# A change to a kernel

A Trainium2 kernel in raw Bass. Each change is traced through the code before it is run; then its result is given, and at the end why.

## The inputs

From the reference program:

~~~python
D_MODEL = 1024
BATCH = 1
SEQ = 1024
DEPTH = 1
GRID_W = 64
CTX_LEN = 256
D_MIX = D_MODEL
D_MLSTM = D_MIX // 2
D_CONV = D_MIX - D_MLSTM
M_HEADS = 4
V_DIM = D_MLSTM // M_HEADS
QK_DIM = V_DIM // 2
D_QK = M_HEADS * QK_DIM
N_GATES = 4 * M_HEADS
CHUNK = 128
CONV_WIDTH = 31
N_EXPERTS = 64
TOP_K = 8
D_EXPERT = D_MODEL // 4
D_SHARED = D_EXPERT
ROUTE_SCALE = 2.5
EXPERT_BLOCK = 128
EPS = 1e-6
IN_SPLITS = (D_QK, 2 * D_QK, 2 * D_QK + D_MLSTM, 2 * D_QK + 2 * D_MLSTM,
             2 * D_QK + 2 * D_MLSTM + N_GATES, 2 * D_QK + 2 * D_MLSTM + N_GATES + D_CONV)
D_IN = 2 * D_QK + 2 * D_MLSTM + N_GATES + 2 * D_CONV
CHUNK_2 = 64
LEFT_CHUNKS = 8
BAND = LEFT_CHUNKS + 1
ATTN_HEADS = 8
HEAD_DIM = 64
D_ATTN = ATTN_HEADS * HEAD_DIM
MAX_REL = 256
REL_FUTURE = CHUNK_2 - 1
N_REL = REL_FUTURE + MAX_REL + 1
D_SSM = D_MODEL // 2
SSM_GROUP = 16
SSM_GROUPS = D_SSM // SSM_GROUP
SSM_STATE = 64
STEP_MIN = 0.001
STEP_MAX = 0.1
N_BRANCH = 2
N_GROUPS = 4
TOP_K_2 = 2
def setup_inputs(seed=0):
    out = dict(first_inputs(seed))
    for name, value in second_inputs(seed + 1).items():
        if name != "x":
            out[name + "_2"] = value
    return out
def setup_inputs(seed=0):
    import zlib
    import numpy as np
    out = dict(_drawn_inputs(seed))
    spreads = {}
    factors = {'conv_ln_b': 2.819,
     'mix_norm_gain_2': 3.657,
     'b_gate_2': 8.0,
     'q_gain_2': 8.0,
     'k_gain_2': 5.985,
     'rel_bias_2': 5.44,
     'ssm_lambda_re_2': 64.0,
     'ssm_log_step_2': 18.887,
     'ssm_b_re_2': 31.728,
     'ssm_b_im_2': 24.624,
     'ssm_c_re_2': 28.848,
     'ssm_c_im_2': 24.952,
     'b_glu_2': 23.275,
     'group_bias_2': 46.705,
     'expert_bias_2': 33.413,
     'ssm_lambda_im_2': 6.289,
     'ffn_norm_gain_2': 4.721}
    for name, (base, spread) in spreads.items():
        noise = np.random.default_rng([zlib.crc32(name.encode()), seed]).standard_normal(out[name].shape)
        drawn = base * np.exp(spread * noise) if base else spread * noise
        out[name] = jnp.asarray(drawn.astype(out[name].dtype))
    for name, factor in factors.items():
        out[name] = (out[name] * factor).astype(out[name].dtype)
    return out
~~~

## The kernel

This version passes the check below. Parts that the changes do not touch are left out, as marked.

~~~python
import math
from contextlib import ExitStack
import concourse.bass as bass
from concourse import mybir
F32 = mybir.dt.float32
F32R = mybir.dt.float32r
I32 = mybir.dt.int32
ACT = mybir.ActivationFunctionType
ALU = mybir.AluOpType
AX_X = mybir.AxisListType.X
P = 128
D = 1024
KD = D // P
T = 1024
NT = T // P
CTX = 256
NC = CTX // P
EPS = 1e-6
NEG = -1.0e30
H1, DK, DV = 4, 64, 128
D_QK, D_V = H1 * DK, H1 * DV
C_QK, C_V, C_O, C_GT = 0, 2 * D_QK, 2 * D_QK + D_V, 2 * D_QK + 2 * D_V
N_GT = 4 * H1
C_GA = C_GT + N_GT
D_CONV = 512
C_GB = C_GA + D_CONV
KC = D_CONV // P
TAPS = 31
GRID = 64
ROWS = T // GRID
PAD = TAPS // 2
STEPS = NC + NT
# ... lines 33 to 35 left out
class Chain:
    def __init__(self, nc, name):
        self.sem, self.n = nc.alloc_semaphore(name), 0
    def then(self, ins):
        self.n += 1
        return ins.then_inc(self.sem, 1)
    def wait(self, eng):
        eng.wait_ge(self.sem, self.n)
# ... lines 44 to 48 left out
def setup(nc, A, out):
    s = State()
    s.nc, s.A, s.out = nc, A, out
    sb = lambda name, shape, dt=F32: nc.alloc_sbuf_tensor(name, shape, dt)
    s.psum = nc.alloc_psum_tensor("psum", [P, 8 * 512], F32)
    s.bank = [s.psum[:, i * 512:(i + 1) * 512] for i in range(8)]
    s.ident = sb("ident", [P, P])
    s.ones = sb("ones", [P, P])
# ... lines 57 to 65 left out
    with nc.sbuf_tensor("x_cut", [P, NT, D], F32) as s.x_cut:
        pass
    s.x = sb("x", [P, NT, D])
    with nc.sbuf_tensor("hT_cut", [P, KD, T], F32) as s.hT_cut:
        pass
    s.hT = sb("hT", [P, KD, T])
    s.x_sums = sb("x_sums", [P, NT])
    s.act_c = Chain(nc, "act_own")
# ... lines 74 to 80 left out
def sem(s, name):
    s.sems.append(s.nc.alloc_semaphore(name))
    return s.sems[-1]
# ... lines 84 to 89 left out
def stage_condition(s):
    nc, A = s.nc, s.A
    with nc.sbuf_tensor("v1", [P, P], F32) as v1, nc.sbuf_tensor("v2", [18, P], F32) as v2, \
            nc.sbuf_tensor("v3", [TAPS * KC, P], F32) as v3, \
            nc.sbuf_tensor("wada", [P, 2, KD, D], F32) as wada, \
            nc.sbuf_tensor("ada_rows", [66, D], F32) as rows:
# ... lines 96 to 106 left out
        with nc.Block() as block:
# ... lines 108 to 156 left out
            def _(act):
# ... lines 158 to 180 left out
                act.activation(section(rows, 1), section(s.psum, 1)[:, 4 * 512:6 * 512], ACT.Copy).then_inc(rows_moved, 1)
# ... lines 182 to 199 left out
class LaterSections:
    TILES, KH = 8, KD // 2
    def __init__(self, s, at, slots, products, part, gain_row):
        self.s, self.at, self.slots, self.products, self.part, self.gain_row = s, at, slots, products, part, gain_row
        self.product_ready, self.added = sem(s, "ada_product_ready"), sem(s, "ada_added")
# ... lines 205 to 207 left out
    def load(self, pool):
        A, s = self.s.A, self.s
        src = A["w_ada"][0].rearrange("(h k p) n -> h p k n", p=P, h=2)
        for h in range(2):
            c0 = (2 + 3 * h) * D
            pool.dma_start(s.gpost[:, h, :], A["b_ada"][0:1, c0:c0 + D].to_broadcast([P, D])).then_inc(self.rows_in, 16)
        n_gain = 0
        for q in range(2 * self.TILES):
# ... lines 216 to 221 left out
            if kh == 0 and (2 + j // 2) % 3 == 2:
# ... lines 223 to 225 left out
                pool.dma_start(self.gain_row[:, j % 2, :], A[name][0:1, (j % 2) * 512:(j % 2) * 512 + 512].to_broadcast([P, 512])).then_inc(self.gain_in[j % 2], 16)
# ... lines 227 to 229 left out
    def multiply(self, act, q):
# ... lines 231 to 233 left out
        for k in range(self.KH):
            n = self.KH * q + k
            if n >= 2:
                act.wait_ge(self.added, n - 1)
            act.activation(self.products[:, n % 2, :], self.slots[q % 2][:, k, :], ACT.Copy,
                           scale=s.cond[:, kh * self.KH + k, 0:1]).then_inc(self.product_ready, 1)
        act.wait_ge(self.product_ready, self.KH * (q + 1))
        act.sem_inc(self.ada_used, 1)
    def add(self, pool, q):
# ... lines 243 to 246 left out
        for k in range(self.KH):
            n = self.KH * q + k
            pool.wait_ge(self.product_ready, n + 1)
            if kh == 0 and k == 0:
                pool.tensor_copy(to, self.products[:, n % 2, :]).then_inc(self.added, 1)
            else:
                pool.wait_ge(self.added, n)
                pool.tensor_tensor(to, to, self.products[:, n % 2, :], ALU.add).then_inc(self.added, 1)
    def tensor(self, pe, j, bank):
        s = self.s
        pe.wait_ge(self.added, 2 * self.KH * (j + 1))
# ... lines 258 to 262 left out
    def finish(self, dve, j, bank):
# ... lines 264 to 278 left out
        dve.sem_inc(self.finished, 1)
def stage_norm(s, name, src, n_tiles, dst, gain, shift, loaded=None, rows_to=None, sums=None, keep=None, also=None):
    nc = s.nc
    G = min(4, n_tiles)
    with nc.sbuf_tensor(f"{name}_sq", [P, 2, D], F32) as sq, \
            nc.sbuf_tensor(f"{name}_xn", [P, n_tiles, D], F32) as xn, \
            nc.sbuf_tensor(f"{name}_ss", [P, n_tiles], F32) as ss, \
            nc.sbuf_tensor(f"{name}_rs", [P, n_tiles], F32) as rs:
        summed, inverted, rooted = sem(s, f"{name}_summed"), sem(s, f"{name}_inverted"), sem(s, f"{name}_rooted")
        normed, turned, moved_a, moved_v = (sem(s, f"{name}_{x}") for x in ("normed", "turned", "moved_a", "moved_v"))
        with nc.Block() as block:
# ... lines 290 to 321 left out
            def _(dve):
# ... lines 323 to 338 left out
                for i in range(0, KD * n_tiles // G, 2):
# ... lines 340 to 342 left out
                    if shift:
                        dve.tensor_scalar(to, of, gain(k), shift(k), ALU.mult, ALU.add).then_inc(moved_v, 1)
                    else:
                        dve.tensor_scalar(to, of, gain(k), None, ALU.mult).then_inc(moved_v, 1)
            @block.tensor
            def _(pe):
                for i in range(KD * n_tiles // G):
# ... lines 350 to 352 left out
                    if i >= 8:
                        pe.wait_ge((moved_v, moved_a)[i % 2], (i - 8) // 2 + 1)
# ... lines 355 to 358 left out
def project_plan():
    gab = lambda m, between=(): [("gb", m, 0), ("ga", m, 0), *between, ("gb", m, 1), ("ga", m, 1)]
    last = [entry for i, part in enumerate((("gb", 3, 0), ("ga", 3, 0), ("gb", 3, 1), ("ga", 3, 1))) for entry in (part, ("gate", i, 0))]
    v = lambda t0, t1: [(kind, t, 0) for t in range(t0, t1) for kind in ("v", "gt")]
    qk = [("qk", m, n) for n in range(3) for m in range(4) if n < 2 or m >= 2]
    plan = gab(0) + [None]
# ... lines 365 to 371 stand in the diff
    nc, A = s.nc, s.A
    plan = project_plan()
    by_act = ("kt", "gb")
    place = []
    count = {True: 0, False: 0}
# ... lines 377 to 393 stand in the diff
                nc.sbuf_tensor("ada_gain", [P, 2, 512], F32) as gain_row:
            at = [i for i, entry in enumerate(plan) if entry[0] == "ada"]
            slots = [s.x[:, t:t + 2, :].rearrange("p t (a n) -> p (t a) n", n=512) for t in (2, 4)]
            later = LaterSections(s, at, slots, s.x[:, 6, :].rearrange("p (a n) -> p a n", n=512), part, gain_row)
            later.tile_done = tile_done
            parts_at = {at[j] - lead: 2 * j + kh for j in range(len(at)) for kh, lead in ((0, 2), (1, 1))}
            @block.sync
# ... lines 401 to 407 stand in the diff
                weights.load(sp, 1, C_V, "v")
                sp.wait_ge(tile_done, gated[3] + 1)
                weights.load_gates(sp, 1)
                sp.wait_ge(tile_done, last_of["v"] + 1)
                weights.load(sp, 1, C_O, "o")
            @block.tensor
            def _(pe):
                for i, (kind, a, n) in enumerate(plan):
# ... lines 416 to 422 stand in the diff
                    if kind == "ada":
# ... lines 424 to 430 stand in the diff
                            last = pe.matmul(bank[:, 0:N_GT if kind == "gt" else 512], h[:, k], w[:, k],
                                             start=(k == 0), stop=(k == KD - 1))
                    elif kind == "kt":
                        if i == first["kt"]:
                            pe.wait_ge(moved_v, place[last_of["qk"]])
                        for m in range(2):
                            last = pe.transpose(bank[:, m * P:(m + 1) * P], s.qkT[:, 2 + m, a * P:(a + 1) * P], s.ident[:, :])
                    else:
                        width = CTX if n == 2 else 512
                        h = s.hcT if n == 2 else s.hT[:, :, n * 512:(n + 1) * 512]
                        if kind == "qk":
# ... lines 442 to 449 left out
            def _(dve):
                dve.wait_ge(biases_in, 64)
# ... lines 452 to 454 left out
                def taps(count):
                    nonlocal taps_done
                    for _ in range(min(count, TAPS * (n_sig // 2) - taps_done)):
# ... lines 458 to 460 left out
                        if tap == 0:
                            dve.wait_ge(moved_v, place[gated[2 * m + 1]])
# ... lines 463 to 467 left out
                for i, (kind, a, n) in enumerate(plan):
                    taps({"kt": 1, "gt": 1, "ada": 0, "gate": 0}.get(kind, 4))
# ... lines 470 to 473 left out
                    if kind == "ada":
                        later.finish(dve, a, bank)
                        dve.sem_inc(moved_v, 1)
                        continue
                    if kind == "gate":
                        gates.vector(dve, a, bank)
                        c.wait(dve)
                        dve.sem_inc(moved_v, 1)
                        continue
                    if kind == "qk":
                        width = CTX if n == 2 else 512
                        bias = s.vec[:, VEC["b_qk"] + a:VEC["b_qk"] + a + 1]
                        moved = dve.tensor_scalar(s.qkT[:, a, n * 512:n * 512 + width], bank[:, 0:width], bias,
                                                  DK ** -0.5 if a >= 2 else 1.0, ALU.add, ALU.mult)
                    elif kind == "v":
                        moved = dve.tensor_tensor(s.v_aug[:, a, :, 0:DV], bank[:, :].rearrange("p (h v) -> p h v", h=H1),
# ... lines 490 to 503 stand in the diff
                        taps(TAPS)
                        dve.wait_ge(sig_ready, n_sig + 1)
                        bias = s.vec[:, VEC["b_gab"] + a:VEC["b_gab"] + a + 1]
                        to = s.upad[:, n * ROWS // 2:(n + 1) * ROWS // 2, PAD:PAD + GRID]
                        moved = dve.scalar_tensor_tensor(to, bank[:, :].rearrange("p (r w) -> p r w", w=GRID), bias,
# ... lines 509 to 511 left out
                    moved.then_inc(moved_v, 1)
                    if i == last_of["gt"]:
                        dve.wait_ge(moved_v, place[i])
# ... lines 515 to 518 left out
            def _(act):
                n_sig = 0
                for i, (kind, a, n) in enumerate(plan):
                    if i in parts_at:
                        later.multiply(act, parts_at[i])
                    if i == last_of["gt"]:
# ... lines 525 to 533 stand in the diff
                    act.wait_ge(tile_done, i + 1)
                    if kind == "kt":
                        act.activation(s.k_tok[:, a, :], bank[:, 0:2 * P], ACT.Copy).then_inc(moved_a, 1)
                    else:
                        if n_sig >= 2:
                            act.wait_ge(moved_v, place[gated[n_sig - 2]])
                        bias = s.vec[:, VEC["b_gab"] + 4 + a:VEC["b_gab"] + 5 + a]
                        act.activation(sig[:, n_sig % 2, :], bank[:, :], ACT.Sigmoid, bias=bias).then_inc(moved_a, 1)
                        act.wait_ge(moved_a, place[i])
                        act.sem_inc(sig_ready, 1)
                        n_sig += 1
            @block.gpsimd
            def _(pool):
                c = s.pool_c
                c.then(pool.memset(s.v_aug[:, :, :, DV:DV + 1], 1.0))
                pool.memset(s.upad[:, :, :], 0.0).then_inc(pads_set, 1)
# ... lines 550 to 555 left out
class Gates:
# ... lines 557 to 567 left out
    def logs(self, dve):
# ... lines 569 to 574 left out
        c.wait(dve)
# ... lines 576 to 610 left out
    def vector(self, dve, step, bank):
# ... lines 612 to 622 left out
        elif step == 2:
# ... lines 624 to 637 left out
            c.wait(dve)
            dve.sem_inc(self.mt_ready, 1)
        else:
            c.link(dve, dve.tensor_copy(s.NMT[:, :], bank[0:NCOL, 0:P]))
class MixerWeights:
    AT = 196576
    def __init__(self, s):
        self.ring = s.nc.alloc_sbuf_tensor_at("w_ring", [P, 2, KD, 512], F32, offset=self.AT)
        self.w_in = s.A["w_in"][0].rearrange("(k p) n -> p k n", p=P)
        self.ready = {k: sem(s, f"w_{k}_in") for k in ("qk", "v", "gt", "o", "gab0", "gab1")}
    def load(self, sp, slot, c0, name, to=0, n=512):
        for k in range(0, KD, 4):
            sp.dma_start(self.ring[:, slot, k:k + 4, to:to + n], self.w_in[:, k:k + 4, c0:c0 + n]).then_inc(self.ready[name], 16)
# ... lines 651 to 660 left out
    s.mixer_weights = MixerWeights(s)
def mixer_inputs(s):
    nc = s.nc
    sb = lambda name, shape: s.mixer.enter_context(nc.sbuf_tensor(name, shape, F32))
    stage_norm(s, "norm_c", s.ctx_tok, NC, s.hcT, lambda k: s.mod[:, 1, k, 1:2], lambda k: s.mod[:, 0, k, 1:2], s.ctx_in, also=s.mixer_weights.load_first)
    stage_norm(s, "norm_x", s.x, NT, s.hT, lambda k: s.mod[:, 1, k, 0:1], lambda k: s.mod[:, 0, k, 0:1], s.x_in)
    s.gates = sb("gates", [P, STEPS, N_GT])
    s.qkT = sb("qkT", [P, 4, T + CTX])
    s.k_tok = sb("k_tok", [P, STEPS, D_QK])
    s.v_aug = sb("v_aug", [P, STEPS, H1, DV + 1])
    s.sig_o = s.x[:, NT // 2:NT, :].rearrange("p t (a n) -> p (t a) n", a=2)
    s.upad, s.y = sb("upad", [P, ROWS, GRID + 2 * PAD]), sb("conv_y", [P, KC, T])
    s.E, s.EM, s.MX, s.EI, s.EN, s.WS, s.EA = (sb(n, [P, STEPS, 2, H1]) for n in ("E", "EM", "MX", "EI", "EN", "WS", "EA"))
# ... lines 674 to 679 stand in the diff
    pairs = [(j, d, k) for j in range(STEPS) for d in range(2) for k in range(H1 // 2)]
    P0 = NC * H1
    PS = (STEPS - 1) * H1
    NV = len(pairs) - P0
    W = DV + 1
    s.h = s.x[:, 0:NT // 2, :].rearrange("p t (a n) -> p (t a) n", a=2)
# ... lines 686 to 692 stand in the diff
    lanes = lambda i: slice(i * DK, (i + 1) * DK)
    with ExitStack() as stack:
        sb = lambda n, shape: stack.enter_context(nc.sbuf_tensor(n, shape, F32))
        neg_mask, decay, pt = sb("neg_mask", [P, 2, P]), sb("decay", [P, 2, H1, P]), sb("pt", [P, 2, 2, P])
        wv, state, inter, hsum = (sb(n, [P, 2, 2, W]) for n in ("wv", "c_state", "inter", "hsum"))
        dn, EA2 = sb("dn", [P, 2, 2, 2]), sb("EA2", [P, STEPS, 2, H1 // 2])
        of_head, of_group, group_of = sb("of_head", [NCOL, H1]), sb("of_group", [NCOL, 2 * STEPS]), sb("group_of", [NCOL, 2 * STEPS])
        NM_high, NM_low = (sb(f"NM_{n}", [NCOL, P]) for n in ("high", "low"))
        NM4 = [sb(f"NM4_{n}", [NCOL, H1, P]) for n in ("high", "low")]
        R = lambda ap: ap.bitcast(F32R)
        masks_set, maxima_set, maxima_done, masked, exp_ready = (sem(s, f"m_{x}") for x in ("masks_set", "maxima_set", "maxima_done", "masked", "exp_ready"))
        scores_done, pt_ready, wv_ready, local_done, state_moved = (sem(s, f"m_{x}") for x in ("scores_done", "pt_ready", "wv_ready", "local_done", "state_moved"))
# ... lines 705 to 710 stand in the diff
        with nc.Block() as block:
            @block.gpsimd
            def _(pool):
                c = s.pool_c
                for p, (j, d, k) in enumerate(pairs[:PS]):
# ... lines 716 to 723 left out
                    for i in range(2):
                        h = 2 * k + i
                        pool.tensor_scalar(wv[:, p % 2, i, :], s.v_aug[:, tile_of(j, d), h, :], s.WS[:, j, d, h:h + 1],
                                           None, ALU.mult).then_inc(wv_ready, 1)
            @block.tensor
            def _(pe):
                def maxima(g):
                    for i in range(2):
# ... lines 732 to 744 stand in the diff
                        last.then_inc(mean_done, 1)
                for p, (j, d, k) in enumerate(pairs):
                    v = p - P0
                    if v in (-4, -3):
                        n = v + 4
                        for m in range(KC):
                            pe.wait_ge(squared, n * KC + m + 1)
                            last = pe.matmul(s.bank[4 + n][:, :], s.ones[:, :], sqy[:, m, n * N:(n + 1) * N], start=(m == 0), stop=(m == KC - 1))
                        last.then_inc(var_done, 1)
                    if v == 0:
                        pe.wait_ge(centred, 2 * KC)
                    if v == 1:
# ... lines 757 to 764 stand in the diff
                            pe.wait_ge(combined, v - 1)
                        pe.wait_ge(state_moved, p - H1 + 1)
                        for i in range(2):
# ... lines 768 to 779 stand in the diff
                    if p < PS:
                        pe.wait_ge(wv_ready, 2 * (p + 1))
                        if p >= 1:
# ... lines 783 to 791 stand in the diff
                    j, d, _ = pairs[P0 + 2 * g]
                    act.wait_ge(masked, g + 1)
                    for h in range(H1):
                        one = decay[:, g % 2, h, :]
# ... lines 796 to 807 stand in the diff
                    if v >= 2:
                        act.wait_ge(combined, v - 1)
                    for i in range(2):
                        h = 2 * k + i
                        act.activation(inter[:, v % 2, i, :], s.bank[out_banks(v) + i][:, 256:256 + W], ACT.Copy,
# ... lines 813 to 815 left out
                    for t, h in ended[2 * r:2 * r + 2]:
                        act.wait_ge(state_moved, H1 * j)
                        s.act_c.wait(act)
                        square(t, h)
# ... lines 820 to 825 stand in the diff
                        s.act_c.wait(act)
                        square(t, h)
                s.act_c.wait(act)
            @block.vector
            def _(dve):
                c = s.dve_c
                heads = lambda i: s.EA[lanes(i), :, :, :].rearrange("p j d (k i) -> p (j d k) i", i=2)[:, :, i]
                unit = s.ident[0:NCOL, 0:NCOL]
                c.then(dve.memset(state[:, :, :, :], 0.0))
                for i in range(2):
                    c.then(dve.tensor_copy(EA2[lanes(i), :, :, :].rearrange("p j d k -> p (j d k)"), heads(i)))
# ... lines 837 to 844 left out
                c.wait(dve)
                dve.sem_inc(maxima_set, 1)
# ... lines 847 to 851 left out
                def mask(g):
# ... lines 853 to 855 left out
                    dve.wait_ge(maxima_done, g + 1)
                    dve.tensor_tensor(decay[:, g % 2, :, :], s.bank[6].rearrange("p (h n) -> p h n", h=H1),
                                      neg_mask[:, d:d + 1, :].to_broadcast([P, H1, P]), ALU.add).then_inc(masked, 1)
# ... lines 859 to 868 stand in the diff
                    if v % 2 == 1 and 0 <= v + 1 < NV:
                        mask((v + 1) // 2)
                    if 0 <= v + 1 < NV:
                        weights(v + 1)
                    if v >= 0:
                        dve.wait_ge(inter_ready, 2 * (v + 1))
                        H, D2 = hsum[:, v % 2, :, :], dn[:, v % 2, :, :]
                        dve.tensor_tensor(H, both(out_banks(v))[:, :, 0:W], inter[:, v % 2, :, :], ALU.add).then_inc(combined, 1)
# ... lines 877 to 881 left out
                        t = tile_of(j, d)
                        first = j < (bwd_tile(t) if not d else t + NC)
                        for i in range(2):
                            h = 2 * k + i
                            to = s.h[:, t, h * DV:(h + 1) * DV]
                            if first:
                                c.then(dve.tensor_scalar(to, H[:, i, 0:DV], D2[:, i, 1:2], None, ALU.mult))
                            else:
                                c.then(dve.scalar_tensor_tensor(to, H[:, i, 0:DV], D2[:, i, 1:2], to, ALU.mult, ALU.add))
# ... lines 891 to 897 stand in the diff
                        dve.wait_ge(var_done, n + 1)
                        dve.tensor_scalar(s.rstd_y[:, n * N:(n + 1) * N], s.bank[4 + n][:, :], 1.0 / D_CONV, EPS,
                                          ALU.mult, ALU.add).then_inc(var_read, 1)
                    if INVERT <= v < INVERT + 2 * KC:
                        dve.wait_ge(var_read, 2)
                        dve.reciprocal(piece(v - INVERT), piece(v - INVERT)).then_inc(y_inv, 1)
                    if SCALE <= v < SCALE + 2 * KC:
# ... lines 905 to 908 left out
                c.wait(dve)
                dve.sem_inc(out_done, 1)
                dve.wait_ge(y_done, 2 * KC)
def stage_mix(s):
# ... lines 913 to 918 stand in the diff
    with nc.Block() as block:
        @block.tensor
        def _(pe):
            for u in range(NU):
                pe.wait_ge(h_ready, 2 * H1 * (u + 1))
                if u >= 2:
                    pe.wait_ge(moved_v, 2 * (u - 1))
# ... lines 926 to 932 left out
        def _(dve):
            c = s.dve_c
            hs = s.hs[:, :]
            def move(u):
                dve.wait_ge(turned, 2 * u + 1)
                for k in range(2):
                    dve.tensor_scalar(to_hT(u, k), half(u, k), gain(k), None, ALU.mult).then_inc(moved_v, 1)
            c.link(dve, dve.tensor_scalar(hs, hs, 1.0 / DV, EPS, ALU.mult, ALU.add))
# ... lines 941 to 946 stand in the diff
                                             s.sig_o[:, t, cols], ALU.mult, ALU.mult).then_inc(h_ready, 1)
                if t >= 3 and t % 2 == 1:
                    move(t // 2 - 1)
            move(NU - 1)
        @block.scalar
# ... lines 952 to 957 stand in the diff
                    g, b = VEC["conv_ln_g"] + m, VEC["conv_ln_b"] + m
                    s.act_c.then(act.activation(s.hT[:, KD // 2 + m, n * N:(n + 1) * N], s.y[:, m, n * N:(n + 1) * N], ACT.Silu,
                                                scale=s.vec[:, g:g + 1], bias=s.vec[:, b:b + 1]))
                act.wait_ge(turned, 2 * u + 2)
                for k in range(2, H1):
                    act.activation(to_hT(u, k), half(u, k), ACT.Copy, scale=gain(k)).then_inc(moved_a, 1)
class Post:
    def __init__(self, s, name, y, post, stack, loaded=None, x_back=None):
# ... lines 966 to 968 left out
        self.ss = stack.enter_context(s.nc.sbuf_tensor(f"{name}_pss", [P, NT], F32))
        self.summed, self.inverted, self.rooted, self.scaled, self.x_summed = (
            sem(s, f"{name}_p_{x}") for x in ("summed", "inverted", "rooted", "scaled", "x_summed"))
        self.added = [sem(s, f"{name}_p_added_{x}") for x in ("v", "p")]
# ... lines 973 to 977 left out
    def sum_x(self, act, t):
        act.wait_ge(self.added[t % 2], t // 2 + 1)
# ... lines 980 to 982 left out
    def add(self, eng, t):
# ... lines 984 to 989 left out
        eng.tensor_tensor(x, x, self.y[:, t % self.slots, :], ALU.add).then_inc(self.added[t % 2], 1)
# ... lines 991 to 1003 left out
class OutNorm:
    LAG = 2
    def __init__(self, s, name, stack, src_T, src_low, w_src, x_src, gain, shift, rows_to, keep, router, src_high=None, post=None, bias_src=None, y=None):
# ... lines 1007 to 1010 left out
        sb = lambda n, shape, dt=F32: stack.enter_context(nc.sbuf_tensor(f"{name}_{n}", shape, dt))
        with nc.sbuf_tensor(f"{name}_w_low", [P, KD, D], F32) as self.w_low:
# ... lines 1013 to 1025 left out
        self.b_in, self.x_in, self.w_cut, self.w_ready, self.src_cut = (new(x) for x in ("b_in", "x_in", "w_cut", "w_ready", "src_cut"))
        self.src_ready = [new(f"src_ready_{x}") for x in ("v", "p")]
        self.spread, self.gain_set, self.shift_set = (new(x) for x in ("spread", "gain_set", "shift_set"))
        self.done, self.moved, self.y_summed, self.y_inverted, self.y_rooted, self.y_scaled = (
            new(x) for x in ("done", "moved", "y_summed", "y_inverted", "y_rooted", "y_scaled"))
        self.added = [new(f"added_{x}") for x in ("v", "p")]
# ... lines 1032 to 1039 left out
    def wait_x(self, eng, t):
        if self.post is None:
            eng.wait_ge(self.moved, 2 * (t + 1))
        else:
            eng.wait_ge(self.added[t % 2], t // 2 + 1)
# ... lines 1045 to 1047 left out
    def sync(self, sp):
# ... lines 1049 to 1052 left out
        if self.bias_src is not None:
            sp.dma_start(self.b[:, :], self.bias_src.to_broadcast([P, D])).then_inc(self.b_in, 16)
# ... lines 1055 to 1099 left out
    def tensor(self, pe):
# ... lines 1101 to 1114 left out
        for t in range(2, NT + self.LAG + 1):
            if t < NT:
                for i in (2 * t, 2 * t + 1):
                    pe.wait_ge(self.moved, i - 3)
# ... lines 1119 to 1123 left out
    def scalar(self, act):
        s, R = self.s, self.R
        act.wait_ge(self.spread, len(self.columns))
        if self.shift:
            act.activation(self.whole(self.shift_row[:, :]), self.split(s.psum[:, 3072:4096]), ACT.Copy).then_inc(self.shift_set, 1)
        for k in range(KD):
            act.activation(R(self.src_high[:, k, :]), self.src_T[:, k, :], ACT.Copy).then_inc(self.src_cut, 1)
            if k % 2 == 1:
                act.wait_ge(self.w_in[k // 2], 16)
                act.activation(R(self.w_high[:, k - 1:k + 1, :]), self.w[:, k - 1:k + 1, :], ACT.Copy).then_inc(self.w_cut, 1)
        def sum_y(t):
            act.wait_ge(self.moved, 2 * (t + 1))
# ... lines 1136 to 1148 left out
        def move(t):
            for h in range(2):
                act.wait_ge(self.turned, 2 * t + h + 1)
                act.activation(s.hT[:, 4 * h:4 * h + 4, t * P:(t + 1) * P], s.bank[4 + h].rearrange("p (k q) -> p k q", k=4), ACT.Copy).then_inc(self.turned_moved, 1)
# ... lines 1153 to 1312 left out
        sb = lambda n, shape: stack.enter_context(self.s.nc.sbuf_tensor(n, shape, F32))
# ... lines 1314 to 1318 left out
        A = self.s.A
# ... lines 1320 to 1347 left out
        c.then(dve.match_replace(out=self.rest[:, t, :], in_to_replace=self.top[:, t, :], in_values=self.biased[:, t, :], imm_value=NEG))
# ... lines 1349 to 1368 left out
def stage_dispatch(s, mo, gate, mask, start, idx, row_w, side=None):
    nc = s.nc
    E, K, NB, name = mo.E, mo.K, mo.NB, mo.name
    with nc.sbuf_tensor(f"{name}_key", [P, NT, E], F32) as key, nc.sbuf_tensor(f"{name}_blocks", [P, E], F32) as blocks, \
            nc.sbuf_tensor(f"{name}_before", [P, NT + 1, E], F32) as before, nc.sbuf_tensor(f"{name}_ends", [P, E + 1], F32) as ends, \
            nc.sbuf_tensor(f"{name}_base", [P, E], F32) as base, nc.sbuf_tensor(f"{name}_keys", [P, NT, 8], F32) as keys, \
            nc.sbuf_tensor(f"{name}_dest", [P, NT, K], I32) as dest, nc.sbuf_tensor(f"{name}_pair", [P, NT, K, 3], F32) as pair, \
            nc.sbuf_tensor(f"{name}_hit", [P, E], F32) as hit, nc.sbuf_tensor(f"{name}_tok_i", [P, NT], I32) as tok_i, \
            nc.sbuf_tensor(f"{name}_empty_i", [P, P], I32) as empty_i, nc.sbuf_tensor(f"{name}_empty", [P, P, 3], F32) as empty, \
            nc.sbuf_tensor(f"{name}_back", [P, P, 3], F32) as back:
# ... lines 1379 to 1462 left out
def stage_experts(s, mo, start, idx, row_w):
# ... lines 1464 to 1467 left out
    with ExitStack() as stack:
        sb = lambda n, shape, dt=F32: stack.enter_context(nc.sbuf_tensor(f"{name}_{n}", shape, dt))
# ... lines 1470 to 1483 left out
        added = sem(s, f"{name}_added")
# ... lines 1485 to 1699 left out
        self.w_in, self.gu_done, self.silu_ready, self.hid_ready, self.down_done, self.moved = (
            sem(s, f"sh_{x}") for x in ("w_in", "gu_done", "silu_ready", "hid_ready", "down_done", "moved"))
# ... lines 1702 to 1706 left out
        A = self.s.A
# ... lines 1708 to 1759 left out
    nc, A = s.nc, s.A
# ... lines 1761 to 1811 left out
GRP, SG, SP_ = 32, 16, 64
GG = GRP // 2
# ... lines 1814 to 1847 left out
class SsmParameters:
# ... lines 1849 to 1851 left out
        sb = lambda name, shape: stack.enter_context(s.nc.sbuf_tensor(name, shape, F32))
# ... lines 1853 to 1871 left out
        self.ins, self.b_in, self.c_in, self.inputs_ready = (sem(s, f"s_{x}") for x in ("ins", "b_in", "c_in", "inputs_ready"))
# ... lines 1873 to 1896 left out
    def tables(self, pool, tmp):
# ... lines 1898 to 1900 left out
        for d in range(L2 + 1):
            pr, pi = wide(self.PW[:, 0, d, :], SG), wide(self.PW[:, 1, d, :], SG)
            cr, ci = self.CT[:, 0], self.CT[:, 1]
            t0, t1 = part(0, GG, SG), part(1, GG, SG)
# ... lines 1905 to 1919 left out
        A = self.s.A
# ... lines 1921 to 2023 left out
def stage_qkv(s, qT, kT, v_tok, q_tok, k_tok, bias, ssm):
    nc, A = s.nc, s.A
    w_src = A["w_in_2"][0].rearrange("(k p) n -> p k n", p=P)
    toks = (q_tok, k_tok, v_tok)
    with nc.sbuf_tensor("w2_ring", [P, 2, KD, 512], F32) as ring, nc.sbuf_tensor("qk_ss", [P, 2, NT * H2], F32) as ss:
        w_ready = [sem(s, f"a_w{i}") for i in range(3)]
        done, copied_v, copied_a, squared, inverted, rooted = (sem(s, f"a_{x}") for x in ("done", "copied_v", "copied_a", "squared", "inverted", "rooted"))
        normed, turned, moved_v, moved_a = (sem(s, f"a_{x}") for x in ("normed", "turned", "moved_v", "moved_a"))
# ... lines 2032 to 2128 left out
class Attention:
# ... lines 2130 to 2132 left out
        sb = lambda name, shape: stack.enter_context(s.nc.sbuf_tensor(name, shape, F32))
# ... lines 2134 to 2138 left out
        self.turned_a, self.turned_v, self.moved_a, self.moved_v = (sem(s, f"t_{x}") for x in ("turned_a", "turned_v", "moved_a", "moved_v"))
# ... lines 2140 to 2148 left out
    def score(self, pe, p):
# ... lines 2150 to 2153 left out
        for a in range(0, n, 512):
            w = min(512, n - a)
            for h in range(2):
                lanes = slice(h * HD, h * HD + HD)
# ... lines 2158 to 2310 left out
def attention2(s, yT, ssm):
    nc = s.nc
    s.gain_q_set = sem(s, "gain_q_set")
    with ExitStack() as ctx:
        sb = lambda name, shape: ctx.enter_context(nc.sbuf_tensor(name, shape, F32))
# ... lines 2316 to 2318 left out
        k_tok = s.x[:, NT // 2:NT, :].rearrange("p t (a n) -> p (t a) n", a=2)
# ... lines 2320 to 2328 left out
def stage_ssm(s, t, yT):
    nc, A = s.nc, s.A
# ... lines 2331 to 2359 left out
    with nc.Block() as block:
# ... lines 2361 to 2391 left out
        def _(pe):
            for i in range(0, GRP // 2, 4):
                for a in range(4):
                    for two in range(2):
                        x = i + a + two * GG
                        g = bank_group(x)
                        lanes = slice(two * SP_, two * SP_ + SP_)
# ... lines 2399 to 2440 left out
            def outputs(m):
                pe.wait_ge(within_moved, m + 5)
                pe.wait_ge(sp_ready, m // 2 + 1)
                for a in range(4):
                    for r in range(2):
                        for two in range(2):
                            x = 4 * m + a + two * GG
                            g = bank_group(x)
                            lanes = slice(two * SP_, two * SP_ + SP_)
# ... lines 2450 to 2568 left out
        sb = lambda name, shape: ctx.enter_context(nc.sbuf_tensor(name, shape, F32))
# ... lines 2570 to 2574 left out
def stage_branches(s, yaT, ysT, mT):
    nc, A = s.nc, s.A
    with nc.sbuf_tensor("h_high", [P, KD, T], F32) as h_high, nc.sbuf_tensor("gw_high", [P, 2, KD, 2, P], F32) as w_high, \
            nc.sbuf_tensor("wb_ring", [P, 2, KD, P], F32) as wb, \
            nc.sbuf_tensor("branch_sig", [P, 2, 2, 512], F32) as sig, nc.sbuf_tensor("branch_tmp", [P, 2, 512], F32) as tmp:
# ... lines 2580 to 2671 left out
        sb = lambda n, shape: stack.enter_context(self.s.nc.sbuf_tensor(n, shape, F32))
# ... lines 2673 to 2678 left out
        A, w, b, NL, w_in = self.s.A, self.w, self.b, self.NL, self.w_in
# ... lines 2680 to 2748 left out
    nc, A = s.nc, s.A
# ... lines 2750 to 2764 left out
def block2(s):
    nc, A = s.nc, s.A
# ... lines 2767 to 2769 left out
    with ExitStack() as merged:
# ... lines 2771 to 2775 left out
        with nc.sbuf_tensor("mT_cut", [P, KD, T], F32) as mT_cut:
# ... lines 2777 to 2808 left out
~~~

## The check

Each version is built for the chip and then run in the instruction-level simulator with its race detector on. The run must end, and the outputs must be finite and agree with the reference within bounds. A version can fail by a data race, a semaphore race, a deadlock, NaN or inf, wrong values, a read of memory that it has not written, or a refusal by the build. The simulator fills memory that was never written with NaN and refuses most reads of bytes that still belong to an earlier tile.

## Change 1, to the kernel above

~~~diff
--- before.py
+++ after.py
@@ -365,7 +365,7 @@
     for i in range(0, 8, 2):
         plan += qk[i:i + 2] + [None]
     plan += qk[8:] + gab(1, [None]) + v(0, 1) + [None] + v(1, 3) + [None] + v(3, STEPS // 2) + gab(2) + v(STEPS // 2, STEPS) + last
-    plan += [("o", t, 0) for t in range(NT)] + [("kt", t, 0) for t in range(STEPS)]
+    plan += [("kt", t, 0) for t in range(STEPS)]
     places = [i for i, entry in enumerate(plan) if entry is None]
     return [entry or ("ada", places.index(i), 0) for i, entry in enumerate(plan)]
 def stage_project(s):
@@ -377,17 +377,17 @@
     for kind, _, _ in plan:
         count[kind in by_act] += 1
         place.append(count[kind in by_act])
-    first = {kind: min(i for i, p in enumerate(plan) if p[0] == kind) for kind in ("qk", "v", "kt", "gt", "o", "ga", "gb")}
-    last_of = {kind: max(i for i, p in enumerate(plan) if p[0] == kind) for kind in ("qk", "v", "kt", "gt", "o", "ga", "gb")}
+    first = {kind: min(i for i, p in enumerate(plan) if p[0] == kind) for kind in ("qk", "v", "kt", "gt", "ga", "gb")}
+    last_of = {kind: max(i for i, p in enumerate(plan) if p[0] == kind) for kind in ("qk", "v", "kt", "gt", "ga", "gb")}
     gated = [i for i, entry in enumerate(plan) if entry[0] == "ga"]
     with nc.sbuf_tensor("b_gt", [P, 2, N_GT], F32) as b_gt:
         weights, ring, w_ready = s.mixer_weights, s.mixer_weights.ring, s.mixer_weights.ready
         w_in = A["w_in"][0].rearrange("(k p) n -> p k n", p=P)
         biases_in = sem(s, "biases_in")
         tile_done, moved_v, moved_a = sem(s, "proj_tile_done"), sem(s, "proj_moved_v"), sem(s, "proj_moved_a")
-        o_added, sig_ready, pads_set = sem(s, "o_added"), sem(s, "sig_ready"), sem(s, "pads_set")
+        sig_ready, pads_set = sem(s, "sig_ready"), sem(s, "pads_set")
         gates = Gates(s)
-        b_v, b_o = s.x[:, 0, 0:512], s.x[:, 0, 512:1024]
+        b_v = s.x[:, 0, 0:512]
         sig = s.x[:, 1, :].rearrange("p (b n) -> p b n", b=2)
         with nc.Block() as block, nc.sbuf_tensor("w_gt", [P, KD, N_GT], F32) as w_gt, \
                 nc.sbuf_tensor("ada_part", [P, 2, 512], F32) as part, \
@@ -401,7 +401,7 @@
             def _(sp):
                 sp.dma_start(w_gt[:, :, :], w_in[:, :, C_GT:C_GT + N_GT]).then_inc(w_ready["gt"], 16)
                 sp.dma_start(b_v, A["b_in"][0:1, C_V:C_V + 512].to_broadcast([P, 512])).then_inc(biases_in, 16)
-                sp.dma_start(b_o, A["b_in"][0:1, C_O:C_O + 512].to_broadcast([P, 512])).then_inc(biases_in, 16)
+                sp.dma_start(s.b_o[:, :], A["b_in"][0:1, C_O:C_O + 512]).then_inc(biases_in, 16)
                 sp.dma_start(b_gt[:, 0, :], A["b_in"][0:1, C_GT:C_GT + N_GT].to_broadcast([P, N_GT])).then_inc(biases_in, 16)
                 sp.dma_start(b_gt[:, 1, :], A["b_gate"].rearrange("a b h -> a (b h)").to_broadcast([P, N_GT])).then_inc(biases_in, 16)
                 sp.wait_ge(tile_done, last_of["qk"] + 1)
@@ -416,7 +416,7 @@
                     bank = s.bank[i % 8]
                     if i >= 8:
                         pe.wait_ge(moved_a if plan[i - 8][0] in by_act else moved_v, place[i - 8])
-                    if kind in ("qk", "v", "gt", "o") and i == first[kind]:
+                    if kind in ("qk", "v", "gt") and i == first[kind]:
                         pe.wait_ge(w_ready[kind], 16 if kind == "gt" else 32)
                     if (kind, n) == ("gb", 0) and a in (0, 2):
                         pe.wait_ge(w_ready[f"gab{a // 2}"], 64)
@@ -424,7 +424,7 @@
                         last = later.tensor(pe, a, bank)
                     elif kind == "gate":
                         last = gates.tensor(pe, a, bank)
-                    elif kind in ("v", "gt", "o"):
+                    elif kind in ("v", "gt"):
                         h = s.hcT[:, :, (a - NT) * P:(a - NT + 1) * P] if a >= NT else s.hT[:, :, a * P:(a + 1) * P]
                         w = w_gt[:, :, :] if kind == "gt" else ring[:, 1]
                         for k in range(KD):
@@ -490,14 +490,6 @@
                                                   b_v.rearrange("p (h v) -> p h v", h=H1), ALU.add)
                     elif kind == "gt":
                         moved = dve.tensor_tensor(s.gates[:, a, :], bank[:, 0:N_GT], b_gt[:, 0, :], ALU.add)
-                    elif kind == "o":
-                        if i == first["o"]:
-                            dve.wait_ge(later.added, 2 * later.KH * later.TILES)
-                        c.then(dve.tensor_tensor(s.sig_o[:, a, :], bank[:, :], b_o, ALU.add))
-                        c.wait(dve)
-                        moved = dve.sem_inc(moved_v, 1)
-                        dve.sem_inc(o_added, 1)
-                        continue
                     else:
                         if n_sig == 0:
                             dve.wait_ge(pads_set, 1)
@@ -525,9 +517,6 @@
                         gates.scalar_logs(act)
                     if (kind, a) == ("gate", 3):
                         gates.scalar_exps(act)
-                    if kind == "o":
-                        act.wait_ge(o_added, a + 1)
-                        s.act_c.then(act.activation(s.sig_o[:, a, :], s.sig_o[:, a, :], ACT.Sigmoid))
                     if kind not in by_act:
                         continue
                     bank = s.bank[i % 8]
@@ -674,6 +663,7 @@
     s.M = sb("M", [P, STEPS + 1, 2, H1])
     s.NMT = sb("NMT", [NCOL, P])
     s.hs = sb("hs", [P, NT * H1])
+    s.b_o = sb("b_o", [1, 512])
     stage_project(s)
 def stage_mlstm(s):
     nc = s.nc
@@ -686,7 +676,9 @@
     tile_of = lambda j, d: bwd_tile(j) if d else fwd_tile(j)
     finished = lambda j: [t for t in range(NT) if max(t + NC, STEPS - 1 - t) == j]
     N, INVERT, SCALE = 512, 0, 2 * KC + 4
-    sqy = s.hT[:, 0:KC, :]
+    sqy = s.x[:, NT // 2:NT, :]
+    w_o = s.mixer_weights.ring[:, 1]
+    local = s.bank[1][:, 0:W]
     s.rstd_y = s.hcT.rearrange("p k c -> p (k c)")[:, 1024:1024 + T]
     halves = [(n, m) for n in range(2) for m in range(KC)]
     piece = lambda i: s.rstd_y[:, i * P:(i + 1) * P]
@@ -705,6 +697,7 @@
         num_done, inter_ready, combined = (sem(s, f"m_{x}") for x in ("num_done", "inter_ready", "combined"))
         mean_done, centred, squared, var_done, var_read = (sem(s, f"y_{x}") for x in ("mean_done", "centred", "squared", "var_done", "var_read"))
         y_inv, y_root, y_done, out_done = (sem(s, f"y_{x}") for x in ("inv", "root", "done", "out_done"))
+        o_done, o_moved = sem(s, "m_o_done"), sem(s, "m_o_moved")
         sq = sb("m_sq", [P, P])
         both = lambda first: s.psum[:, first * 512:(first + 2) * 512].rearrange("p (i n) -> p i n", i=2)
         out_banks = lambda v: 2 + 2 * (v % 2)
@@ -732,13 +725,24 @@
                         last = pe.matmul(s.bank[6].rearrange("p (h n) -> p h n", h=H1), R(group_of[:, NC * 2 + g:NC * 2 + g + 1]).to_broadcast([NCOL, P]),
                                          R(NM4[i][:, :, :]), start=(i == 0), stop=(i == 1))
                     last.then_inc(maxima_done, 1)
-                def scores(v):
+                def scores(v, i):
                     j, d, k = pairs[P0 + v]
                     t0 = tile_of(j, d) * P
-                    for i in range(2):
-                        last = pe.matmul(s.bank[i][:, 0:P], s.qkT[lanes(i), 2 + k, t0:t0 + P], s.qkT[lanes(i), k, t0:t0 + P],
-                                         start=True, stop=True)
-                    last.then_inc(scores_done, 1)
+                    if i == 1:
+                        pe.wait_ge(scores_done, 2 * v + 1)
+                    pe.matmul(s.bank[0][:, i * P:(i + 1) * P], s.qkT[lanes(i), 2 + k, t0:t0 + P], s.qkT[lanes(i), k, t0:t0 + P],
+                              start=True, stop=True).then_inc(scores_done, 1)
+                def gate_product(i):
+                    t, k = divmod(i, KD)
+                    if k == 0:
+                        if t == 0:
+                            pe.wait_ge(s.mixer_weights.ready["o"], 32)
+                        else:
+                            pe.wait_ge(o_moved, t)
+                        pe.matmul(s.bank[7][:, :], s.ones[0:1, :], s.b_o[:, :], start=True, stop=False)
+                    last = pe.matmul(s.bank[7][:, :], s.hT[:, k, t * P:(t + 1) * P], w_o[:, k], start=False, stop=(k == KD - 1))
+                    if k == KD - 1:
+                        last.then_inc(o_done, 1)
                 for n, m in halves:
                     last = pe.matmul(s.bank[2 + n][:, :], s.ones[:, :], s.y[:, m, n * N:(n + 1) * N], start=(m == 0), stop=(m == KC - 1))
                     if m == KC - 1:
@@ -757,8 +761,9 @@
                         pe.wait_ge(var_read, 2)
                     if v == -1:
                         pe.wait_ge(maxima_set, 1)
+                        scores(0, 0)
                         maxima(0)
-                        scores(0)
+                        scores(0, 1)
                     if v >= 0:
                         t0, bank = tile_of(j, d) * P, out_banks(v)
                         if v >= 2:
@@ -768,12 +773,13 @@
                             pe.matmul(s.bank[bank + i][:, 256:256 + W], s.qkT[lanes(i), k, t0:t0 + P], state[lanes(i), d, k, :],
                                       start=True, stop=True)
                         pe.wait_ge(pt_ready, v + 1)
-                        if v + 1 < NV:
-                            scores(v + 1)
                         for i in range(2):
+                            if v + 1 < NV:
+                                scores(v + 1, i)
                             last = pe.matmul(s.bank[bank + i][:, 0:W], pt[:, v % 2, i, :], s.v_aug[:, tile_of(j, d), 2 * k + i, :],
                                              start=True, stop=True)
                         last.then_inc(num_done, 1)
+                        gate_product(2 * v)
                         if v % 2 == 0 and v + 2 < NV:
                             pe.wait_ge(masked, v // 2 + 1)
                             maxima(v // 2 + 1)
@@ -783,9 +789,11 @@
                             pe.wait_ge(state_moved, p)
                         for i in range(2):
                             h = 2 * k + i
-                            last = pe.matmul(s.bank[7][lanes(i), 0:W], s.k_tok[:, tile_of(j, d), h * DK:(h + 1) * DK],
+                            last = pe.matmul(local[lanes(i), :], s.k_tok[:, tile_of(j, d), h * DK:(h + 1) * DK],
                                              wv[:, p % 2, i, :], start=True, stop=True)
                         last.then_inc(local_done, 1)
+                    if v >= 0:
+                        gate_product(2 * v + 1)
             @block.scalar
             def _(act):
                 def exps(g):
@@ -796,12 +804,17 @@
                         act.activation(one, one, ACT.Exp, bias=s.E[:, j, d, h:h + 1]).then_inc(exp_ready, 1)
                 def square(t, h):
                     s.act_c.then(act.activation(sq[:, :], s.h[:, t, h * DV:(h + 1) * DV], ACT.Square, accum_out=s.hs[:, t * H1 + h:t * H1 + h + 1]))
+                def move_gate(t):
+                    act.wait_ge(o_done, t + 1)
+                    act.activation(s.sig_o[:, t, :], s.bank[7], ACT.Copy).then_inc(o_moved, 1)
                 for i, (n, m) in enumerate(halves):
                     act.wait_ge(centred, i + 1)
                     act.activation(sqy[:, m, n * N:(n + 1) * N], s.y[:, m, n * N:(n + 1) * N], ACT.Square).then_inc(squared, 1)
                 exps(0)
                 for v in range(NV):
                     j, d, k = pairs[P0 + v]
+                    if v % 4 == 0 and v:
+                        move_gate(v // 4 - 1)
                     if v % 2 == 1 and v + 1 < NV:
                         exps(v // 2 + 1)
                     act.wait_ge(num_done, v + 1)
@@ -820,6 +833,7 @@
                     if v == SCALE - 2:
                         act.wait_ge(y_inv, 2 * KC)
                         act.activation(s.rstd_y, s.rstd_y, ACT.Sqrt).then_inc(y_root, 1)
+                move_gate(NT - 1)
                 act.wait_ge(out_done, 1)
                 for t in finished(STEPS - 1):
                     for h in range(H1):
@@ -859,10 +873,10 @@
                 def weights(v):
                     k = pairs[P0 + v][2]
                     dve.wait_ge(exp_ready, 2 * (v + 1))
-                    dve.wait_ge(scores_done, v + 1)
+                    dve.wait_ge(scores_done, 2 * (v + 1))
                     if v >= 2:
                         dve.wait_ge(num_done, v - 1)
-                    dve.tensor_tensor(pt[:, v % 2, :, :], both(0)[:, :, 0:P], decay[:, v // 2 % 2, 2 * k:2 * k + 2, :],
+                    dve.tensor_tensor(pt[:, v % 2, :, :], s.bank[0][:, 0:2 * P].rearrange("p (i n) -> p i n", i=2), decay[:, v // 2 % 2, 2 * k:2 * k + 2, :],
                                       ALU.mult).then_inc(pt_ready, 1)
                 for p, (j, d, k) in enumerate(pairs):
                     v = p - P0
@@ -891,7 +905,7 @@
                     if p < PS:
                         dve.wait_ge(local_done, p + 1)
                         C = state[:, d, k, :]
-                        dve.scalar_tensor_tensor(C, C, EA2[:, j, d, k:k + 1], s.bank[7][:, 0:W],
+                        dve.scalar_tensor_tensor(C, C, EA2[:, j, d, k:k + 1], local,
                                                  ALU.mult, ALU.add).then_inc(state_moved, 1)
                     if v in (-2, -1):
                         n = v + 2
@@ -913,6 +927,7 @@
     nc = s.nc
     N, NU = 512, NT // 2
     h_inv, h_root, h_ready, turned, moved_v, moved_a = (sem(s, f"x_{x}") for x in ("h_inv", "h_root", "h_ready", "turned", "moved_v", "moved_a"))
+    sig_ready = sem(s, "x_sig_ready")
     half = lambda u, k: s.bank[4 + 2 * (u % 2) + k // 2][:, (k % 2) * 2 * P:(k % 2 + 1) * 2 * P]
     to_hT = lambda u, k: s.hT[:, k, u * 2 * P:(u + 1) * 2 * P]
     gain = lambda k: s.vec[:, VEC["norm_g"] + k:VEC["norm_g"] + k + 1]
@@ -941,6 +956,7 @@
             dve.reciprocal(hs, hs).then_inc(h_inv, 1)
             dve.wait_ge(h_root, 1)
             for t in range(NT):
+                dve.wait_ge(sig_ready, t + 1)
                 for h in range(H1):
                     cols = slice(h * DV, (h + 1) * DV)
                     dve.scalar_tensor_tensor(s.h[:, t, cols], s.h[:, t, cols], s.hs[:, t * H1 + h:t * H1 + h + 1],
@@ -952,6 +968,8 @@
         def _(act):
             act.wait_ge(h_inv, 1)
             act.activation(s.hs[:, :], s.hs[:, :], ACT.Sqrt).then_inc(h_root, 1)
+            for t in range(NT):
+                act.activation(s.sig_o[:, t, :], s.sig_o[:, t, :], ACT.Sigmoid).then_inc(sig_ready, 1)
             for u in range(NU):
                 for i in (2 * u, 2 * u + 1):
                     n, m = divmod(i, KC)
~~~

### Trace

**Step 1. Inventory, in diff order.**
- `project_plan`: the eight `("o", t, 0)` tiles go; `last` is followed directly by ten `kt` tiles.
- `first`, `last_of`: lose "o". `o_added` goes. `b_o` leaves `s.x[:, 0, 512:1024]`.
- SP: the bias DMA targets `s.b_o[:, :]`, [1, 512], still +16 on `biases_in`.
- PE, DVE, Act: the "o" branches go, with the waits on `later.added`, `w_ready["o"]` and `o_added`.
- `mixer_inputs`: `b_o`, 2048 bytes per partition.
- `stage_mlstm`: `sqy` moves from `s.hT` to x tiles 4..7; `w_o` is ring slot 1; `local` moves from bank 7 to bank 1; `o_done` and `o_moved` are new.
- PE: `scores(v, i)` puts both halves in bank 0; `gate_product` uses bank 7.
- Act: `move_gate` copies bank 7 to `sig_o`.
- DVE: `weights` waits for double counts and reads bank 0; the state update reads bank 1.
- `stage_mix`: `x_sig_ready`, eight Sigmoids on Act and a DVE wait.

**Step 2. Project bookkeeping.** `place` and `count` are recomputed from the new plan, and PE uses `place[i - 8]`, so bank recycling follows it. `by_act` is still kt and gb. Four DMAs of 16 meet `dve.wait_ge(biases_in, 64)`. The load of C_O into slot 1 waits for `tile_done` at `last_of["v"] + 1`; v is the last printed reader of `ring[:, 1]`, and gt reads `w_gt`. The later gb/ga tiles wait for separate "gab1" loads; the slot choice inside `load_gates` is not printed. Nothing printed reuses slot 1 wrongly.

**Step 3. Do the convolution taps still finish?** `taps` runs 4 per ordinary tile and 1 per kt. Each ga calls `taps(TAPS)`. After the last ga, `n_sig` is 8, so the cap is 31·4 = 124, with 31 taps left for m = 3. Formerly the o tiles gave 32 taps, enough alone. Now the ten kt tiles give 10, leaving 21. Whether a flush follows the loop lies in the left-out lines 515 to 518. The printed lines neither show a flush nor exclude one. This stays an open risk, not a finding.

**Step 4. Removed `later.added` wait.** It guarded `sig_o` against the weight slots in x tiles 2..5 and products in tile 6. The new first writer of x tiles 4..7 is the `sqy` square, in the next Block. `later.tensor` waits for `added` at 2·KH·(j+1), so its tiles cannot complete before the adds that read the products. `multiply` also waits for its own reads of the slots. The removed wait has no remaining client.

**Step 5. Bias and weights in the new stage.** `s.b_o` is written by an SP DMA that DVE awaited in project, before `stage_mlstm`. `s.ones[0:1, :]` against [1, 512] is K=1, M=128, N=512, one fp32 bank, both operands from partition 0. `w_o` is awaited by `ready["o"]` at 32, exactly the two DMAs of `load`. `ready` semaphores already cross stages through `load_first`.

**Step 6. Does anything overwrite the ring or hT?** Slot 1 begins at 196576 + 16384 = 212960 and ends at 229344. The mixer's printed tensors come to about 79.7 KB, mlstm's to about 21.4 KB, and x and hT to 65.5 KB. The remaining persistent ones are partly hidden, so no total can be formed; 2 KB of growth is small. `s.hT` was written in mlstm only as `sqy`, which has moved. Its next printed writers are in `stage_mix`, a later Block.

**Step 7. Gate product counts.** There are 40 pairs, P0 = 8 and NV = 32, so the calls cover 0..63 = NT·KD. At v=0, i=0 and 1: bias, then k=0 and 1 of t=0. At v=3, i=7 stops and `o_done` becomes 1. At v=4, i=8 waits for `o_moved` ≥ 1. At v=31, i=63 gives `o_done` 8. Act calls `move_gate(0)` at v=4 and `move_gate(6)` at v=28, then `move_gate(7)` after the loop. All eight are moved once.

**Step 8. Can PE and Act wait on each other at v=4?** PE stops in `gate_product(8)`, before `maxima(3)`. To reach `move_gate(0)` Act must finish v=3: it needs `exps(2)`, whose `maxima(2)` PE issued at v=2, and `num_done` ≥ 4, issued at v=3. Its `state_moved` wait in the ended loop is for H1·j, earlier pairs only. `maxima(3)` is first needed by DVE at v=5. At v=28 the same distances hold. The Act wait on `y_inv` at v=10 needs DVE through v=7 only. No cycle appears.

**Step 9. Bank 0 with two row tiles.** Halves i=0 and i=1 use partitions 0..63 and 64..127, different row tiles, into one bank. The Trainium skill's PSUM page says two such writes in one bank × quadrant collide. For i=1, `pe.wait_ge(scores_done, 2 * v + 1)` requires that half 0 of this v has completed: 2v earlier increments plus one. For the next i=0, `pt_ready` v+1 is awaited, and `weights(v)` waited for 2(v+1), so half 1 is complete and DVE has read it. At v=-1 half 0 is first in the bank. No partial sum spans the second start.

**Step 10. Bank 1 and bank 7.** `local` alternates column halves with K=128, and `state_moved` ≥ p guards reuse. DVE no longer spans bank 1 in `weights`, so the move creates no conflict there. Bank 7: the K=1 matmul has start=True, M=128, so it clears all four quadrants; the eight products use start=False and add. The K=1 write and the K=128 write share row group 0, so they are not disjoint tiles of one tiling mode, the case the skill names. Act reads only after stop, and the next start waits for `o_moved`.

**Step 11. `sqy` against `sig_o`.** They share bytes: `sig_o[:, 0]` is `sqy[:, 0, 0:512]`. PE reads `sqy` at v=-4 and -3; `move_gate(0)` waits for an `o_done` carried by a PE matmul at v=3. The tensor engine page states that matmuls complete in program order, so these reads are over. `square` writes only `sq` and `hs`, and `s.h` is x tiles 0..3.

**Step 12. `stage_mix`.** Each Sigmoid increments `sig_ready` on completion, and DVE waits for t+1 before reading `sig_o[:, t]`. Act's only prior wait is `h_inv`, which DVE issues before its t loop. In-place fp32 SBUF activation is legal, and its input was written in the preceding Block.

**Step 13. Weighing.** No printed line yields a certain fault. The riskiest new access is the second half of scores in bank 0, closed by the wait on `2 * v + 1`; then the gate move over `sqy`, closed by `o_done`. Doubt remains over the trailing conv taps (wrong values if unflushed) and hidden allocation near the ring. The forecast is that it passes.

Verdict before the run: it passes the check (chance of passing: 76 in 100).

### Result

The version passed the check. It also gave the right result on a Trainium2 chip.

## Why change 1 passed

A near version failed with a data race:

~~~text
PsumBankConflict: PSUM bank conflict (core 0): DVE READ(psum) and the earlier PE WRITE(psum) both use PSUM bank 1, partitions 0-31, and nothing orders them: the earlier instruction is PE instruction #572 and engine DVE is only synchronized with PE instructions through #568.
Prior Instruction I-2128 :  PE Matmult out=[dt.float32@psum_set+512:[[4096, 128], [1, 128]]] in=[dt.float32@qkT_set+327680:[[5120, 64], [1, 128]], dt.float32@qkT_set+330240:[[5120, 64], [1, 128]]] start_tensor_calc=True stop_tensor_calc=True tile_size=(64, 128) tile_position=(64, 0)  update:S[m_scores_done]++1
[cut]
~~~

From that version to this one (the hunks that bear on the fault; one other is left out):

~~~diff
--- before.py
+++ after.py
@@ -679,5 +679,5 @@
     sqy = s.x[:, NT // 2:NT, :]
     w_o = s.mixer_weights.ring[:, 1]
-    local = s.bank[1][:, 256:256 + W]
+    local = s.bank[1][:, 0:W]
     s.rstd_y = s.hcT.rearrange("p k c -> p (k c)")[:, 1024:1024 + T]
     halves = [(n, m) for n in range(2) for m in range(KC)]
@@ -726,11 +726,11 @@
                                          R(NM4[i][:, :, :]), start=(i == 0), stop=(i == 1))
                     last.then_inc(maxima_done, 1)
-                def scores(v):
+                def scores(v, i):
                     j, d, k = pairs[P0 + v]
                     t0 = tile_of(j, d) * P
-                    for i in range(2):
-                        last = pe.matmul(s.bank[i][:, 0:P], s.qkT[lanes(i), 2 + k, t0:t0 + P], s.qkT[lanes(i), k, t0:t0 + P],
-                                         start=True, stop=True)
-                    last.then_inc(scores_done, 1)
+                    if i == 1:
+                        pe.wait_ge(scores_done, 2 * v + 1)
+                    pe.matmul(s.bank[0][:, i * P:(i + 1) * P], s.qkT[lanes(i), 2 + k, t0:t0 + P], s.qkT[lanes(i), k, t0:t0 + P],
+                              start=True, stop=True).then_inc(scores_done, 1)
                 def gate_product(i):
                     t, k = divmod(i, KD)
@@ -773,7 +774,7 @@
                                       start=True, stop=True)
                         pe.wait_ge(pt_ready, v + 1)
-                        if v + 1 < NV:
-                            scores(v + 1)
                         for i in range(2):
+                            if v + 1 < NV:
+                                scores(v + 1, i)
                             last = pe.matmul(s.bank[bank + i][:, 0:W], pt[:, v % 2, i, :], s.v_aug[:, tile_of(j, d), 2 * k + i, :],
                                              start=True, stop=True)
@@ -873,8 +874,8 @@
                     k = pairs[P0 + v][2]
                     dve.wait_ge(exp_ready, 2 * (v + 1))
-                    dve.wait_ge(scores_done, v + 1)
+                    dve.wait_ge(scores_done, 2 * (v + 1))
                     if v >= 2:
                         dve.wait_ge(num_done, v - 1)
-                    dve.tensor_tensor(pt[:, v % 2, :, :], both(0)[:, :, 0:P], decay[:, v // 2 % 2, 2 * k:2 * k + 2, :],
+                    dve.tensor_tensor(pt[:, v % 2, :, :], s.bank[0][:, 0:2 * P].rearrange("p (i n) -> p i n", i=2), decay[:, v // 2 % 2, 2 * k:2 * k + 2, :],
                                       ALU.mult).then_inc(pt_ready, 1)
                 for p, (j, d, k) in enumerate(pairs):
~~~

Bank 1 was the easiest place to break: `local` is now `s.bank[1][:, 0:W]`, read by the DVE state update.

In the near version `scores(v)` still wrote its second half to `s.bank[i][:, 0:P]`. The message names that write: PE #572, `psum_set+512`, `tile_position=(64, 0)`, updating `m_scores_done`. Its columns were disjoint from `local` at 256, but the conflict is counted by bank, as the message and the PSUM page both say.

The DVE reader is not named; likely it is the state update of the previous pair. The named write is the second half of `scores(0)`, which PE issues at v=-1 behind `pe.wait_ge(maxima_set, 1)`, and that does not wait for the update. `pe.wait_ge(state_moved, p)` comes only later, before the next `local` product. DVE was synchronized only through #568.

This version writes both halves to `s.bank[0][:, i * P:(i + 1) * P]`, and `weights` reads bank 0 alone. In bank 1 only `local` remains, ordered by `local_done` and `state_moved`.

Sharing bank 0 puts two row tiles in one bank, which the PSUM page forbids at the same time. `pe.wait_ge(scores_done, 2 * v + 1)` separates the halves, and `pt_ready` separates one pair from the next.

The trace in hindsight. Steps 9 and 10 decided it. Step 9 gives the right order in bank 0. Step 10 clears bank 1 through `weights` and `state_moved`, but does not test a PE score write against the DVE read of `local`, the near version's likely pair; step 1 does record that both halves sit in bank 0. 

Recounted: 40 pairs, P0 = 8, NV = 32, gate products 0..63, eight moves; 21 taps left after ten kt tiles.

Steps 3, 2 and 6 met left-out lines. The pass shows that the remaining taps are done somewhere, though not where, and that the hidden slot choice and the allocation near the ring are sound.

To carry over. When a PSUM accumulator moves into a bank that another matmul used, list every write and read of that bank whatever its columns, and check the order of each cross-engine pair; where two row tiles of one tiling mode then share a bank × quadrant, look for a completion wait or an explicit drain between them.
